# A change to a kernel

A Trainium2 kernel in Tile. Each change is traced through the code before it is run; then its result is given, and at the end why.

## The inputs

From the reference program:

~~~python
D_MODEL = 1024
BATCH = 1
SEQ = 256
DEPTH = 2
HEAD_DIM = 64
ROPE_THETA = 10000.0
NORM_EPS = 1e-6
NEG_INF = -1e30
D_FF = 4 * D_MODEL
Q_BLOCK = 128
MAX_POS_OFFSET = 4096
MLA_HEADS = 8
MLA_Q_RANK = 384
MLA_KV_RANK = 256
MLA_NOPE = 64
MLA_ROPE = 32
MLA_V = 64
DIL_CONFIGS = ((128, 1), (512, 4), (2048, 16))
DIL_GROUPS = len(DIL_CONFIGS)
DIL_HEADS = 4
DIFF_HEADS = 4
DIFF_DIM = 64
MOBA_HEADS = 8
MOBA_BLOCK = 256
MOBA_TOPK = 3
MOBA_Q_CHUNK = 32
N_EVEN = (DEPTH + 1) // 2
N_ODD = DEPTH // 2
EVEN_IN = MLA_Q_RANK + MLA_KV_RANK + MLA_ROPE + 3 * DIL_GROUPS * DIL_HEADS * HEAD_DIM
EVEN_OUT = MLA_HEADS * MLA_V + DIL_HEADS * HEAD_DIM
ODD_IN = 3 * DIFF_HEADS * 2 * DIFF_DIM + 3 * MOBA_HEADS * HEAD_DIM
ODD_OUT = DIFF_HEADS * 2 * DIFF_DIM + MOBA_HEADS * HEAD_DIM
DEPTH_2 = 1
GRID_W = 64
CTX_LEN = 256
MIX_WIDTH = D_MODEL // 2
GQA_HEADS = MIX_WIDTH // HEAD_DIM
GQA_KV_HEADS = GQA_HEADS // 4
NA_HEADS = MIX_WIDTH // HEAD_DIM
NA_WIN_ROWS = 8
N_BRANCHES = 4
def setup_inputs(seed=0):
    out = dict(first_inputs(seed))
    for name, value in second_inputs(seed + 1).items():
        if name != "x":
            out[name + "_2"] = value
    return out
def setup_inputs(seed=0):
    import zlib
    import numpy as np
    out = dict(_drawn_inputs(seed))
    spreads = {}
    factors = {'mla_q_lat_norm': 8.0,
     'mla_kv_lat_norm': 5.971,
     'mla_q_norm': 6.568,
     'mla_k_norm': 5.599,
     'dil_q_norm': 8.0,
     'dil_k_norm': 8.0,
     'diff_q_norm': 4.539,
     'diff_k_norm': 8.0,
     'diff_subln': 3.087,
     'moba_q_norm': 8.0,
     'moba_k_norm': 8.0,
     'norm1_g_2': 8.0,
     'q_norm_g_2': 8.0,
     'k_norm_g_2': 8.0,
     'na_rpb_2': 64.0,
     'conv_b_2': 64.0,
     'conv_norm_g_2': 62.477,
     'final_norm_g_2': 8.284,
     'norm2_g_2': 8.0,
     'router_bias_2': 4.167}
    for name, (base, spread) in spreads.items():
        noise = np.random.default_rng([zlib.crc32(name.encode()), seed]).standard_normal(out[name].shape)
        drawn = base * np.exp(spread * noise) if base else spread * noise
        out[name] = __import__('jax').numpy.asarray(drawn.astype(out[name].dtype))
    for name, factor in factors.items():
        out[name] = (out[name] * factor).astype(out[name].dtype)
    return out
~~~

## The kernel

This version passes the check below. Parts that the changes do not touch are left out, as marked.

~~~python
import math
from contextlib import ExitStack
import numpy as np
import concourse.bass as bass
import concourse.tile as tile
from concourse import mybir
from concourse._compat import with_exitstack
F32 = mybir.dt.float32
F32R = mybir.dt.float32r
I32 = mybir.dt.int32
AF = mybir.ActivationFunctionType
ALU = mybir.AluOpType
AX = mybir.AxisListType
PSUM = bass.MemoryType.PSUM
P = 128
EPS = 1e-6
BIG = 3.0e38
NEG = -1e30
D = 1024
S = 256
# ... lines 21 to 27 stand in the diff
PACE_DIFF = ()
PACE_MOBA = ()
PACE_MLA = ()
# ... lines 31 to 39 stand in the diff
OTHERS = 4
REST = 2
SHARE = 4
SPLIT_NORM = 1
PRE = ()
XADD = ()
ROOMS = ["hi"] * 5 + ["A5", "ada"]
FIRST_ROOMS = ["A4", "A5", "ada"] + ["hi"] * 5 + ["A2"]
AHEAD = ((0, 0, 0, 0, 1, 1, 1, 1), (1, 1, 1, 1, 1, 1, 1, 1))
EXTRA = [(), ("A4",), ("A4",), (), (), ()]
GATE = [((2,2),(1,1)), ((),()), ((2,2),(1,1)), ((),())]
FILL_FIRST = [3, 3, 0, 0, 0, 1]
FILL_DIL = [0, 2, 3, 0]
POOL_EVEN = ()
PT = 1
# ... lines 55 to 61 stand in the diff
COLS_1024 = [(0, 512), (512, 1024)]
PE_COLS = [(512, (0, 1024)), (256, (512, 1536)), (256, (768, 1792))]
def units(K, cols, inner=1):
    us = [(k0, min(k0 + 512, K), c0, c1) for c0, c1 in cols for k0 in range(0, K, 512)]
    return us if inner else sorted(us)
def even_units():
    return [(k, k + P, 0, 672) for k in range(0, D, P)] + units(D, EVEN_COLS)
def pack(w, us):
    out = []
    for k0, k1, c0, c1 in us:
        b = w[k0:k1, c0:c1].reshape((k1 - k0) // P, P, c1 - c0)
        out.append(b.transpose(1, 0, 2).reshape(-1))
    return np.concatenate(out)
GQ, GK, GV, NQ, NK, NV, FU, CU, GL = 0, 512, 640, 768, 1280, 1792, 2304, 2816, 3840
MERGE = (2, 0, 3, 1)
HALF = list(range(0, 64, 2)) + list(range(1, 64, 2))
IN2_ORDER = (
    [GK + 64 * h + d for h in range(2) for d in HALF] + list(range(GV, GV + 128))
    + [GQ + 64 * h + d for h in range(8) for d in HALF]
    + list(range(CU, CU + 1024)) + list(range(NK, NK + 512)) + list(range(NV, NV + 512))
    + list(range(NQ, NQ + 512)) + list(range(FU, FU + 512))
    + [GL + D * n + c for n in MERGE for c in range(D)]
)
IN2_COLS = [(0, 256)] + [(256 + 512 * i, 768 + 512 * i) for i in range(15)]
GAINS = [("mla_q_lat_norm", 384), ("mla_kv_lat_norm", 256), ("mla_q_norm", 96), ("mla_k_norm", 96),
         ("dil_q_norm", 64), ("dil_k_norm", 64), ("diff_q_norm", 64), ("diff_k_norm", 64),
         ("diff_subln", 128), ("moba_q_norm", 64), ("moba_k_norm", 64), ("diff_lambda", 256),
         ("q_norm_g_2", 64), ("k_norm_g_2", 64), ("router_bias_2", 16)]
GOFF = {}
_o = 0
for _n, _w in GAINS:
    GOFF[_n] = (_o, _w)
    _o += _w
NGAIN = _o
NGAIN1 = GOFF["q_norm_g_2"][0]
def constants():
    q = np.arange(P)[:, None]
    k = np.arange(S)[None, :]
    rel = q + P - k
    ok = [rel >= 0, (rel >= 0) & (rel <= 128), (rel >= 0) & (rel % 4 == 0), (rel >= 0) & (rel % 16 == 0)]
    masks = np.stack([np.where(m, 0.0, NEG) for m in ok], 1)
    t = np.arange(S)
    f = invf()[32:]
    ang = np.concatenate([np.float32(t // 64)[:, None] * f, np.float32(t % 64)[:, None] * f], 1).astype(np.float64)
    ax = np.stack([np.cos(ang), np.sin(ang)], 1).reshape(2, P, 2, 32).transpose(1, 0, 2, 3)
    parts = [
        np.eye(P),
        np.broadcast_to(invf(), (P, 48)),
        (np.arange(P)[:, None] % 32 == 0) & (np.arange(P)[:, None] // 64 == np.arange(2)[None, :]),
        masks.reshape(P, 1024),
        (np.arange(P)[:, None] < np.arange(P)[None, :]) * 1.0,
        np.broadcast_to(np.arange(P), (P, P)),
        ax.reshape(P, 128),
        np.broadcast_to(16.0 - np.arange(16), (P, 16)),
        np.arange(P)[:, None],
        np.arange(P)[:, None] % NE == np.arange(NE)[None, :],
    ]
    return np.concatenate([np.asarray(x, np.float32) for x in parts], 1)
CONST_W = 128 + 1024 + 128 + 128 + 128 + 16 + 1 + 16 + 48 + 2
def invf():
    return np.array(INVF, np.uint32).view(np.float32)
INVF = [
    0x3f800000, 0x3f3ff911, 0x3f0ff59a, 0x3ed7e89b, 0x3ea1e89b, 0x3e72d424, 0x3e361887, 0x3e088d77,
    0x3dcccccd, 0x3d99940e, 0x3d6655c3, 0x3d2cba15, 0x3d0186e2, 0x3cc24350, 0x3c91ad39, 0x3c5a7bf1,
    0x3c23d70a, 0x3bf5b9b0, 0x3bb8449c, 0x3b8a2e77, 0x3b4f3e37, 0x3b1b690d, 0x3ae91528, 0x3aaec98e,
    0x3a83126f, 0x3a44948c, 0x3a136a16, 0x39dd1726, 0x39a5cb5f, 0x3978a814, 0x393a7753, 0x390bd472,
    0x3f800000, 0x3f0ff59a, 0x3ea1e89b, 0x3e361887, 0x3dcccccd, 0x3d6655c3, 0x3d0186e2, 0x3c91ad39,
    0x3c23d70a, 0x3bb8449c, 0x3b4f3e37, 0x3ae91528, 0x3a83126f, 0x3a136a16, 0x39a5cb5f, 0x393a7753,
]
def dft():
    def cs(n):
        a = 2 * np.pi * np.outer(np.arange(n), np.arange(n)) / n
# ... lines 134 to 194 left out
    def next(self):
        k0, k1, c0, c1 = self.us[self.at]
        n = (k1 - k0) // P * (c1 - c0)
        ap = bass.AP(tensor=self.ap.tensor, offset=self.ap.offset + self.off, ap=[[n, P], [1, n]])
        self.at += 1
        self.off += n * P
        return ap, (k1 - k0) // P, c1 - c0
class Block:
# ... lines 203 to 210 left out
    def slot(self, tag, shape, dt=F32):
        return self.T(shape, tag, 1, dt)
# ... lines 213 to 221 left out
    def unit(self, st):
# ... lines 223 to 226 left out
        for k0 in range(0, kt, step):
# ... lines 228 to 234 left out
            for k in range(k1 - k0):
                his.append(hi[:, k * w:k * w + w])
                los.append(lo[:, k * w:k * w + w])
# ... lines 238 to 272 left out
    def proj(self, *args):
        for _ in self.proj_steps(*args):
            pass
    def proj_steps(self, st, K, acts, evac, tag="pj"):
# ... lines 277 to 281 left out
        for i0 in range(0, len(acts), 2):
            pss = [self.ps(tag=tag) for _ in range(2)] if len(parts) > 1 else [None] * 2
            for k0, k1 in parts:
                for i, (ah, al, t0) in list(enumerate(acts))[i0:i0 + 2]:
# ... lines 286 to 289 left out
                    if k1 == n:
                        self.late.append([0, evac(i, ps[:, :w], w)])
# ... lines 292 to 302 left out
    def native_steps(self, st, hf, evac):
# ... lines 304 to 306 left out
        for k0 in (0, 4):
            for t in range(2):
# ... lines 309 to 311 left out
                if k0:
                    self.late.append([0, evac(t, pss[t], w)])
# ... lines 314 to 321 left out
    def weave(self, main, side, gemv=(), pace=()):
        gemv, pace = iter(gemv), iter(pace)
        for _ in main:
# ... lines 325 to 327 left out
            if n:
                self.fill(n)
        for _ in side:
            pass
        self.fill(sum(gemv))
# ... lines 333 to 335 left out
    def silu_row(self, i):
        nc = self.nc
        c = self.T([P, D], "crow", 2)
        nc.sync.dma_start(c, self.A["c3"][i:i + 1].to_broadcast([P, D]))
        e = self.T([P, D], "xn")
        nc.scalar.activation(e, c, AF.Tanh, scale=0.5)
        nc.vector.scalar_tensor_tensor(c, e, 1.0, c, op0=ALU.add, op1=ALU.mult)
        nc.vector.tensor_scalar(c, c, 0.5, None, op0=ALU.mult)
        return c
    def gemv(self, *args, **kw):
        for _ in self.gemv_steps(*args, **kw):
            pass
    def later(self, *args, **kw):
        self.todo.append(self.gemv_steps(*args, **kw))
    def fill(self, n):
        with self.tc.issue_after(self.last.ins):
            for _ in range(n):
                while self.todo and next(self.todo[0], None) is None:
                    self.todo.pop(0)
    def gemv_steps(self, block, row, mod, js, tiles=(), bias=True, pool=()):
        nc = self.nc
        tiles = list(tiles)
        def load(j, wt):
            off = (block * 48 + j) * P * D
            nc.sync.dma_start(wt, bass.AP(tensor=self.A["adaT"].tensor, offset=off, ap=[[D, P], [1, D]]))
        for j, wt in zip(js, tiles):
            load(j, wt)
        for j in js:
            if tiles:
                wt = tiles.pop(0)
            else:
                wt = self.T([P, D], "ada")
                load(j, wt)
            for r, m in zip(row, mod):
                o = wt if r is row[-1] else self.T([P, D], "xn")
                if j in pool:
                    nc.gpsimd.tensor_tensor(o, wt, r, ALU.mult)
                    nc.scalar.activation(o, o, AF.Copy, accum_out=m[:, j:j + 1])
                else:
                    nc.vector.tensor_tensor_reduce(out=o, in0=wt, in1=r, scale=1.0, scalar=0.0, op0=ALU.mult,
                                                   op1=ALU.add, accum_out=m[:, j:j + 1])
            if bias and j == js[-1]:
                for m in mod:
                    s = slice(js[0], j + 1)
                    nc.vector.tensor_tensor(m[:, s], m[:, s], self.cols[:, block * 48 + js[0]:block * 48 + j + 1], ALU.add)
            yield j + 1
    def scale_cols(self, mod, j, gain):
        a = self.T([P, 8], "acol", 8)
        self.nc.vector.scalar_tensor_tensor(a, mod[:, j:j + 8], 1.0, self.cols[:, gain:gain + 8], op0=ALU.add, op1=ALU.mult)
# ... lines 385 to 413 left out
    def before_norm(self, mod, scale, gain, shift, gates):
        rows = self.row(self.scale_cols(mod, scale, gain)), self.row(mod[:, shift:shift + 8], "xn", 1)
        self.norm = self.norm_T(rows, gates)
    def norm_T(self, rows, gates):
# ... lines 418 to 427 left out
        for t, x in enumerate(self.x):
# ... lines 429 to 439 left out
            for g in range(2):
# ... lines 441 to 449 left out
                else:
                    ends.append([nc.scalar.copy(hh[:, o, v], pv), V.tensor_tensor(hl[:, o, v], pv, hh[:, o, v], ALU.subtract)])
            ends.append(())
# ... lines 453 to 562 left out
    def setup(self):
# ... lines 564 to 593 left out
        for t in range(2):
            x = self.T([P, D], f"x{t}")
            nc.sync.dma_start(x, A["x"][t * P:t * P + P])
            self.x.append(x)
# ... lines 598 to 614 left out
        self.crow0 = self.row(col, "crow")
# ... lines 616 to 640 left out
    def first_columns(self):
        nc, A = self.nc, self.A
        V = nc.vector
        tiles = [[[self.slot(s, [P, 2 * D])] for s in ("O0", "O1", "A1", "A0")]]
# ... lines 645 to 647 left out
        xnT = self.slot("A2", [P, 8, S])
# ... lines 649 to 661 left out
        tiles.append([[self.T([P, D], n, 2)] for n in ("ada", "ada", "row", "row")])
        for t in tiles[1]:
            self.pe_load(t, 256)
        us.append(self.unit(self.st))
        rooms = [self.slot(s, [P, 2, D]) for s in ("A4", "A5")]
        tiles.append([[r[:, i]] for r in rooms for i in range(2)])
        for t in tiles[2]:
            self.pe_load(t, 256)
        for (w, (c0, _)), ts in zip(PE_COLS, tiles):
# ... lines 671 to 678 left out
            for k in range(j.start, j.stop):
# ... lines 680 to 688 left out
                if len(us) < 8:
                    us.append(self.unit(self.st))
        yield
    def trig(self, pos, inv):
# ... lines 693 to 696 left out
        tt = iter(range(8))
# ... lines 698 to 705 left out
        c1, c2 = 201.0 / 128.0, float(np.float32(round((math.pi / 2 - 201 / 128) * 2 ** 22) / 2 ** 22))
        c3 = math.pi / 2 - c1 - c2
        r = a
        for c in (c1, c2, c3):
# ... lines 710 to 767 left out
    def even(self):
        nc, A = self.nc, self.A
        self.rope_room = ("xn", 1)
        mod = self.mod[0]
# ... lines 772 to 775 left out
        ck = self.slot("A1", [P, 2, 2, S], F32R)
# ... lines 777 to 796 left out
        qT, kT = self.slot("A2", [P, 8, S]), self.slot("A3", [P, 8, S])
# ... lines 798 to 832 left out
        for a, b in ((16, 24), (24, 40)):
            self.later(0, [self.crow0], [mod], range(a, b), pool=POOL_EVEN)
        dv = [self.T([P, D], n, 2) for n in ("row", "crow")]
        for c in range(2):
# ... lines 837 to 839 left out
            self.fill(FILL_FIRST[c])
        for c in range(2):
            self.proj(su, 384, [(cq[:, 0], cq[:, 1], 0), (cq[:, 0], cq[:, 1], P)], q_evac(c))
            self.fill(FILL_FIRST[2 + c])
        sk = Stream(A["ukv"], units(256, COLS_1024))
        for c in range(2):
            self.proj(sk, 256, [(ck[:, 0], ck[:, 1], 0), (ck[:, 0], ck[:, 1], P)], kv_evac(c))
            self.fill(FILL_FIRST[4 + c])
# ... lines 848 to 851 left out
        dq, dk = self.slot("A0", [P, 6, S]), self.slot("A1", [P, 6, S])
        def dilated_qk():
            for name, dst, n in (("dil_q_norm", dq, "tabq"), ("dil_k_norm", dk, "tabk")):
                tab = self.rope_tab(self.gain(name), self.cos[:, :, :32], self.sin[:, :, :32], 32, n)
                for c in range(2):
                    def f(t, ps, w):
                        return self.qk(ps, 6, tab, t, lambda d, o=dst[:, c * 3:c * 3 + 3, t * P:t * P + P]: self.to_T(o, d, 3))
                    yield from self.proj_steps(st, D, acts, f)
# ... lines 860 to 864 left out
        def dilated():
# ... lines 866 to 885 left out
            last = iter(())
            for h0 in range(0, 4, 2):
                ss = []
                for i in range(2):
                    s = self.slot(("A2", "A3", "H0", "H1")[h0 + i], [P, 2048])[:, :9 * P]
# ... lines 891 to 911 left out
                    ss.append(s)
                    yield
                    next(last, None)
                last = values(ss, h0)
            for _ in last:
                pass
        out = self.out_proj(Stream(A["even_out"], units(768, COLS_1024, 0)), 6, oT)
        self.weave(self.after_tail(dilated()), out, FILL_DIL, PACE_DIL)
        g1 = self.row(mod[:, 16:24])
        self.before_norm(mod, 32, 152, 24, GATE[0])
        out.finish(g1, self.mlp_first(0))
        self.dump("o0", oT[0][:, :6].bitcast(F32))
    def causal(self, H, qk, v, scale, oT, k0, rooms=(None, None), tag=lambda: "po"):
        nc = self.nc
        def values(ss, h0):
            pT = []
            for i in range(2):
                pT.append(self.T([P, 512], ("pt", "es")[i]))
                self.to_T(pT[i][:, :3 * P].rearrange("p (n t) -> p n t", n=3), ss[i], 3, nc.vector.tensor_copy if i else None)
                if i == 0:
                    yield
            o = self.ps(tag=tag())[:, :S]
            for b in range(2):
                for i in range(2):
                    nc.tensor.matmul(o[i * 64:i * 64 + 64, b * P:], v(h0 + i, b), pT[i][:, b * S:b * P + S],
                                     start=b == 0, stop=b == 1)
            self.split(oT[0][:, k0 + h0 // 2], oT[1][:, k0 + h0 // 2], o)
            yield
        last = iter(())
        for h0 in range(0, H, 2):
            ss = []
            for i in range(2):
                sm = self.T([P, 4], "sm", 8)
                s = self.causal_p(*qk(h0 + i), scale, sm[:, :2], rooms[i])
                nc.vector.reciprocal(sm[:, 2:], sm[:, :2])
                self.times(nc.vector, s[:, :P], sm[:, 2:3])
                self.times(nc.scalar, s[:, P:3 * P], sm[:, 3:])
                ss.append(s)
                yield
                next(last, None)
            last = values(ss, h0)
        self.tail = last
    def after_tail(self, g):
        tail = self.tail
        for _ in tail:
            next(g)
        yield from g
    def out_proj(self, st, K, oT):
        return OutProj(self, st, K, oT)
    def mlp_first(self, l):
        nc = self.nc
        self.s1 = Stream(self.A[f"w1_{l}"], units(D, [(512 * j, 512 * j + 512) for j in range(8)]))
        self.force = list(FORCE[l])
        us = [self.unit(self.s1) for _ in range(2)]
        yield
        hh, hl = self.h
        rs = []
        for t in range(2):
            v = slice(t * P, t * P + P)
            ps = self.ps()
            for k in range(8):
                wh, wl = [x[k % 4] for x in us[k // 4][:2]]
                self.mm3(ps, (hh[:, k, v], hl[:, k, v]), (wh, wl), k == 0, k == 7)
            r = self.w()
            nc.scalar.activation(r, ps, AF.Relu)
            nc.scalar.activation(r, r, AF.Square)
            rs.append(r)
            if t == 0:
                yield
        self.first = rs
    def mlp(self, l):
        nc, A = self.nc, self.A
        mod = self.mod[l]
# ... lines 985 to 992 stand in the diff
            self.todo.append(self.block2_rows())
            context = self.context()
        def second(c, ah, al):
            wh, wl = self.unit(s2)[:2]
            order = ([(k, t, j) for k in range(4) for t in range(2) for j in range(2)] if c < 7
                     else [(k, t, j) for t in range(2) for j in range(2) for k in range(4)])
            for k, t, j in order:
                v = slice(t * P, t * P + P)
                s = slice(j * 512, j * 512 + 512)
                self.mm3(acc[t][j], (ah[:, k, v], al[:, k, v]), (wh[k][:, s], wl[k][:, s]),
                         c == 0 and k == 0, c == 7 and k == 3)
        pend = None
        for c in range(8):
            if c == 0:
                next(self.begun, None)
            else:
                us = [self.unit(self.s1) for _ in range(2)]
            aa = self.slot(f"A{c % 4}", [P, 2, 4, S], F32R)
            ah, al = aa[:, 0], aa[:, 1]
            if c == 0:
                self.out_T(self.first[0], (ah, al), 0, 0)
                pend = (c, ah, al)
                self.fill(FILL[l][c])
                continue
            pss = [self.ps((P, 2, S)) for _ in range(2)]
            for k0 in range(0, 8, KO):
                if c == 1 and k0 == LAST_T:
                    self.out_T(self.first[1], pend[1:], 0, 1)
                for n in range(4):
                    ps = pss[n // 2]
                    for k in range(k0, k0 + KO):
                        wh, wl = [x[k % 4][:, n * P:n * P + P] for x in us[k // 4][:2]]
                        mm = nc.tensor.matmul
                        mm(ps[:, n % 2], wh, hh[:, k], start=k == 0 and n % 2 == 0, stop=False)
                        mm(ps[:, n % 2], wh, hl[:, k], start=False, stop=False)
                        mm(ps[:, n % 2], wl, hh[:, k], start=False, stop=k == 7 and n % 2 == 1)
            for n2, ps in enumerate(pss):
                s = slice(n2 * 2, n2 * 2 + 2)
                r = self.w().rearrange("p (n t) -> p n t", n=2)
                nc.scalar.activation(r, ps, AF.Relu)
                nc.scalar.activation(r, r, AF.Square)
                self.split(ah[:, s], al[:, s], r)
            if pend:
                second(*pend)
            pend = (c, ah, al)
            self.fill(FILL[l][c])
            if l == 1:
                for _ in range(CONTEXT[c]):
                    next(context, None)
        g2 = self.row(mod[:, 40:48])
        self.before_norm(self.mod[l + 1], 8, 160 + 16 * l, 0, GATE[2 * l + 1])
        second(*pend)
        ev = self.add_gated(g2)
        for t in range(2):
            for j in range(2):
                ev(j)(t, acc[t][j], 512)
            next(self.norm)
# ... lines 1050 to 1059 stand in the diff
        mod = self.mod[1]
        st = Stream(A["odd_in"], units(D, ODD_COLS))
        lam_init = 0.8 - 0.6 * math.exp(-0.3)
        lv = self.gain("diff_lambda")
        lam = self.T([P, 3], "lam")
        for i in range(2):
            j = self.w()
            nc.vector.tensor_tensor_reduce(out=j[:, :64], in0=lv[:, i * 128:i * 128 + 64], in1=lv[:, i * 128 + 64:i * 128 + 128], scale=1.0,
                                           scalar=0.0, op0=ALU.mult, op1=ALU.add, accum_out=lam[:, i:i + 1])
        nc.scalar.activation(lam[:, :2], lam[:, :2], AF.Exp)
        nc.vector.scalar_tensor_tensor(lam[:, 2:], lam[:, 1:2], -lam_init, lam[:, 0:1], op0=ALU.add, op1=ALU.subtract)
        def qk_(names, qk):
            for name, dst, n in ((names[0], qk[:, 0], "tabq"), (names[1], qk[:, 1], "tabk")):
                tab = self.rope_tab(self.gain(name), self.cos[:, :, :32], self.sin[:, :, :32], 32, n)
                def f(t, ps, w):
                    return self.qk(ps, 8, tab, t, lambda d, o=dst[:, :, t * P:t * P + P]: self.to_T(o, d, 4))
                yield from self.native_steps(st, self.hf, f)
        def val(v):
            def g(t, ps, w):
                nc.scalar.copy(v[:, t], ps)
            yield from self.native_steps(st, self.hf, g)
        q1, v1 = self.slot("A0", [P, 2, 4, S]), self.slot("A1", [P, 2, 512])
        q2, v2 = self.slot("A2", [P, 2, 4, S]), self.slot("A3", [P, 2, 512])
        oT = (self.slot("O0", [P, 8, S], F32R), self.slot("O1", [P, 8, S], F32R))
        def difference():
            o_ps = [self.ps(tag="po") for _ in range(2)]
            def finish(t):
                ov = o_ps[t].rearrange("p (h d) -> p h d", h=4)
                r = self.head_rstd(ov, 4, 128)
                nc.vector.tensor_scalar(r, r, 1.0 - lam_init, None, op0=ALU.mult)
                o = self.w()
                o3 = o.rearrange("p (h d) -> p h d", h=4)
                nc.vector.tensor_tensor(o3, ov, self.bc(r, [P, 4, P], 2), ALU.mult)
                nc.vector.tensor_tensor(o3, o3, self.bc(self.gain("diff_subln"), [P, 4, P], 1), ALU.mult)
                return lambda: self.out_T(o, oT, 0, t)
            def values(hd, p):
                pT = self.T([P, 512], "pt")
                self.to_T(pT[:, :3 * P].rearrange("p (n t) -> p n t", n=3), p, 3)
                for t in range(2):
                    for b in range(t + 1):
                        nc.tensor.matmul(o_ps[t][:, hd * P:hd * P + P], pT[:, (t + b) * P:(t + b) * P + P], v1[:, b, hd * P:hd * P + P],
                                         start=b == 0, stop=b == t)
                yield
                if hd == 3:
                    ends = [finish(t) for t in range(2)]
                    for _ in range(REST):
                        yield
                    for f in ends:
                        f()
                        yield
            last = iter(())
            for hd in range(4):
                ps = []
                sums = self.T([P, 2, 2], "fsum", 4)
                for m in range(2):
                    q, k = [q1[m * 64:m * 64 + 64, i, hd] for i in range(2)]
                    ps.append(self.causal_p(q, k, 0.125, sums[:, m]))
                    yield
                    if m == 0:
                        next(last, None)
                ri = self.T([P, 2, 2], "fri", 4)
                nc.vector.reciprocal(ri, sums)
                nc.vector.tensor_scalar(ri[:, 1], ri[:, 1], lam[:, 2:], None, op0=ALU.mult)
                for t, (a, b) in enumerate(((0, P), (P, 3 * P))):
                    nc.vector.tensor_scalar(ps[1][:, a:b], ps[1][:, a:b], ri[:, 1, t:t + 1], None, op0=ALU.mult)
                    nc.vector.scalar_tensor_tensor(ps[0][:, a:b], ps[0][:, a:b], ri[:, 0, t:t + 1], ps[1][:, a:b], op0=ALU.mult, op1=ALU.add)
                last = values(hd, ps[0])
            self.tail = last
        half = lambda x, h: x[h % 2 * 64:h % 2 * 64 + 64, h // 2]
        difference_on = [True]
        def whole(main):
            yield from main
            yield from self.tail
        def difference_whole():
            yield from whole(difference())
            difference_on.pop()
        moba = whole(self.causal(8, lambda h: (half(q2[:, 0], h), half(q2[:, 1], h)), lambda h, n: v2[:, n, h * 64:h * 64 + 64],
                                 0.125, oT, 4, ("H0", "H1"), lambda: "pj" if difference_on else "po"))
        def side():
            yield from qk_(("moba_q_norm", "moba_k_norm"), q2)
# ... lines 1140 to 1151 stand in the diff
        g1 = self.row(mod[:, 16:24])
        self.before_norm(mod, 32, 168, 24, GATE[2])
        out.finish(g1, self.mlp_first(1))
        self.dump("o1", oT[0].bitcast(F32))
    def proj_T(self, st, hs, evac, step):
        nc = self.nc
        us = [self.unit(st) for _ in range(2)]
        for n0 in range(0, 4, 2):
            one = len(hs) == 1 and PT
            pss = [self.ps() for _ in range(1 if one else 2)]
            for k0 in (0, 4):
                for n in (n0, n0 + 1):
                    for i, (hh, hl) in enumerate(hs):
                        j = n - n0 if one else i
                        ps = pss[0 if one else n - n0]
                        o = ps[:, j * S:j * S + S]
                        for k in range(k0, k0 + 4):
                            wh, wl = [x[k % 4][:, n * P:n * P + P] for x in us[k // 4][:2]]
                            nc.tensor.matmul(o, wh, hh[:, k], start=k == 0 and (j == 0 or not PT), stop=False)
                            nc.tensor.matmul(o, wh, hl[:, k], start=False, stop=False)
                            nc.tensor.matmul(o, wl, hh[:, k], start=False, stop=k == 7 and j == (1 if one else len(hs) - 1))
                    if k0 and step == 1:
                        evac(n, pss[n - n0])
                        yield
            if step == 2:
                for n in (n0, n0 + 1):
                    evac(n, pss[0][:, (n - n0) * S:(n - n0) * S + S] if one else pss[n - n0][:, :S])
                yield
    def context(self):
        nc = self.nc
        ac = self.scale_cols(self.modc, 8, 176)
        xc = self.slot("A5", [P, 2, D])
        nc.sync.dma_start(xc, self.A["ctx"].rearrange("(t p) d -> p t d", p=P))
        ssc = self.T([P, 2, 2], "ssc")
        for t in range(2):
            for j in range(2):
                junk = self.w()
                nc.scalar.activation(junk, xc[:, t, j * 512:j * 512 + 512], AF.Square, accum_out=ssc[:, t, j:j + 1])
        g = self.norm_cols([xc[:, 0], xc[:, 1]], ssc, ac, self.modc[:, 0:8], "A4", "O")
        self.hc = next(g)
        yield from g
    def mixer(self):
        nc, A = self.nc, self.A
        V = nc.vector
        mod, hc = self.mod[2], self.hc
        h = self.h
        acts = [(h[0], h[1], 0), (h[0], h[1], P)]
        four = acts + [(hc[0], hc[1], 0), (hc[0], hc[1], P)]
        st = Stream(A["in2"], units(D, IN2_COLS))
        tq = self.rope_tab(self.gain("q_norm_g_2"), self.acos, self.asin, 32, "tabq")
        tk = self.rope_tab(self.gain("k_norm_g_2"), self.acos, self.asin, 32, "tabk")
        gkT = self.slot("A0", [P, 2, 2, 512], F32R)
        gqT = self.slot("A4", [P, 8, S], F32R)
        room = self.slot("A3", [P, 2, D])
        gv, nqT = room[:, 0, :512].rearrange("p (b n) -> p b n", b=4), room[:, 1].rearrange("p (n t) -> p n t", n=4)
        def keys(i, d):
            both = self.w(512, F32R).rearrange("p (x h c d) -> p x h c d", x=2, h=2, c=2)
            src = self.bc(d[:, :P].rearrange("p (h d) -> p h d", h=2), [P, 2, 2, 64], 2)
            self.split(both[:, 0], both[:, 1], src)
            self.to_T(gkT[:, :, :, i * P:i * P + P].rearrange("p x h t -> p (x h) t"), both.rearrange("p x h c d -> p (x h c d)").bitcast(F32), 4)
        def f(i, ps, w):
            i = (i + 2) % 4
            nc.scalar.copy(gv[:, i], ps[:, P:])
            return self.qk(ps[:, :P], 2, tk if i < 2 else self.gain("k_norm_g_2"), i, lambda d: keys(i, d))
        self.proj(st, D, four[2:] + four[:2], f)
        def queries(t, d):
            both = self.T([P, 8, 2, 64], "xn", dt=F32R)
            self.split(both[:, :, 0], both[:, :, 1], d.rearrange("p (h d) -> p h d", h=8))
            both = both.rearrange("p h x d -> p (h x d)").bitcast(F32)
            for g in range(2):
                self.to_T(gqT[:, g * 4:g * 4 + 4, t * P:t * P + P], both[:, g * 512:g * 512 + 512], 4, lambda o, i: nc.scalar.mul(o, i, 0.125))
# ... lines 1223 to 1226 left out
        def attend(scores, v, y):
# ... lines 1228 to 1239 left out
            last = iter(())
            for h0 in range(0, 8, 2):
                if h0 % 4 == 0:
                    o_ps = self.ps(tag="po")
                for t in range(2):
                    ss = []
                    for i in range(2):
# ... lines 1247 to 1252 left out
                        ss.append(s)
# ... lines 1254 to 1256 left out
            for _ in last:
                pass
# ... lines 1259 to 1286 left out
        nkT = self.slot("A1", [P, 4, 512])
        zz = self.slot("A2", [P, 2, 4, S])
        z, za = zz[:, 0], zz[:, 1]
        nvs, us = [], []
        def others():
            def f(n, ps):
                nc.scalar.mul(za[:, n], ps, 0.5)
            yield from self.proj_T(st, [h], f, 2)
# ... lines 1295 to 1298 left out
            yield from self.proj_T(st, [h], f, 2)
            ready.append(1)
            def f(n, ps):
                nc.scalar.copy(nkT[:, n], ps)
            yield from self.proj_T(st, [h, hc], f, 1)
            def f(i, ps, w):
                held.append(ps)
                if i:
                    if not nvs:
                        nvs.append(self.slot("O0", [P, 4, 512]))
# ... lines 1309 to 1312 left out
            yield from self.proj_steps(st, D, four[2:] + four[:2], f)
            def f(n, ps):
                nc.scalar.mul(nqT[:, n], ps, 0.125)
            yield from self.proj_T(st, [h], f, 2)
            us.append(self.slot("O1", [P, 2, 512]))
            def f(t, ps, w):
                nc.scalar.copy(us[0][:, t], ps)
            yield from self.proj_steps(st, D, acts, f)
# ... lines 1321 to 1335 left out
        for _ in range(OTHERS):
            next(side)
        self.flush()
        fills = iter(FILL_GQA)
        for _ in attend(gqa, lambda h, b: gv[:, b, h // 4 * 64:h // 4 * 64 + 64], y0):
            self.fill(next(fills, 0))
            for _ in range(EARLY_CONV if ready else 0):
                next(cv, None)
            next(side, None)
        for _ in side:
            pass
        nv, u = nvs[0], us[0]
        y2, y1 = [self.slot(s, [P, 2, 4, S], F32R) for s in ("A4", "A0")]
        fl = self.load(A["dft"][:, :1024]).rearrange("p (t f) -> p t f", t=2)
        fg = self.load(A["dft"][:, 1024:])
        for g in range(4):
            ps = self.ps()
            for t in range(2):
                nc.tensor.matmul(ps, u[:, t, g * P:g * P + P], fl[:, t], start=t == 0, stop=t == 1)
            a = self.w()
            nc.scalar.copy(a, ps)
            p2 = self.ps()
            nc.tensor.matmul(p2[:, :S], fg[:, :P], a[:, :S], start=True, stop=False)
            nc.tensor.matmul(p2[:, :S], fg[:, P:2 * P], a[:, S:], start=False, stop=True)
            self.split(y2[:, 0, g], y2[:, 1, g], p2[:, :S])
        def normed(y):
            sq = self.T([P, D], "xn")
            sqv = sq.rearrange("p (c t) -> p c t", c=4)
            nc.scalar.activation(sqv, conv, AF.Square)
            ps = self.ps()
            for t in range(2):
                for n in range(4):
                    nc.tensor.matmul(ps[:, t:t + 1], sqv[:, n, t * P:t * P + P], self.ones[:, :1], start=n == 0, stop=n == 3)
            rc = self.T([P, 2], "rc")
            V.tensor_copy(rc, ps[:, :2])
            self.inv_sqrt(rc, rc, 512)
            r = self.ps()[:, :S]
            for t in range(2):
                nc.tensor.transpose(r[:, t * P:t * P + P], rc[:, t:t + 1].to_broadcast([P, P]), self.ident)
            for n in range(4):
                V.scalar_tensor_tensor(conv[:, n], conv[:, n], self.cols[:, 196 + n:197 + n], r, op0=ALU.mult, op1=ALU.mult)
            e = self.T([P, D], "xn")
            ev = e.rearrange("p (c t) -> p c t", c=4)
            nc.scalar.activation(ev, conv, AF.Tanh, scale=0.5)
            V.scalar_tensor_tensor(conv, ev, 1.0, conv, op0=ALU.add, op1=ALU.mult)
            self.split(y[:, 0], y[:, 1], conv, 0.5)
        sb = Stream(A["branch"], units(512, COLS_1024) * 4)
        m = self.slot("O1", [P, 2, D])
        def merge(n, y):
            for j in range(2):
                es = []
                def f(t, ps, w):
                    e = self.T([P, 512], "es")
                    nc.scalar.activation(e, ps, AF.Tanh, scale=0.5)
                    es.append(e)
                yield from self.proj_steps(st, D, acts, f)
                def f(t, ps, w):
                    v = m[:, t, j * 512:j * 512 + 512]
                    if n == 2:
                        V.scalar_tensor_tensor(v, es[t], 1.0, ps, op0=ALU.add, op1=ALU.mult)
                    else:
                        V.scalar_tensor_tensor(es[t], es[t], 1.0, ps, op0=ALU.add, op1=ALU.mult)
                        V.tensor_tensor(v, v, es[t], ALU.add)
                    if n == 1:
                        self.out_T(v, mT, j * 4, t, 0.5)
                self.proj(sb, 512, [(y[:, 0], y[:, 1], 0), (y[:, 0], y[:, 1], P)], f)
                yield
        def merges():
            yield from merge(2, y2)
            yield from merge(0, y0)
            for _ in cv:
                pass
            y3 = self.slot("A4", [P, 2, 4, S], F32R)
            normed(y3)
            yield
            yield from merge(3, y3)
        side = merges()
        fills = iter(FILL_NA)
        for _ in attend(na, lambda h, b: nv[:, b, h * 64:h * 64 + 64], y1):
            for _ in range(CONV):
                next(cv, None)
            self.fill(next(fills, 0))
            next(side, None)
# ... lines 1419 to 1428 stand in the diff
        so = Stream(A["out2"], units(D, COLS_1024))
        ev = self.add_gated(g1, False)
        self.before_route()
        for j in range(2):
            def f(t, ps, w):
                ev(j)(t, ps, w)
                s = slice(j * 512, j * 512 + 512)
                o = self.xT[:, j * 4:j * 4 + 4, t * P:t * P + P]
                self.to_T(o, self.x[t][:, s], 4, self.copied)
                with self.behind(self.last_copy):
                    self.square(t, j)
                V.tensor_tensor(self.h2[:, t, s], self.x[t][:, s], self.ar[:, s], ALU.mult)
                self.logits(t, range(4 * j, 4 * j + 4))
            self.proj(so, D, [(mT[0], mT[1], 0), (mT[0], mT[1], P)], f)
            if j == 0:
                self.sg = Stream(A["gu"], units(D, COLS_1024) * 16)
                self.units0 = [self.expert_unit(self.sg) for _ in range(2)]
    def copied(self, out, in_):
        self.last_copy = self.nc.scalar.copy(out, in_)
    def before_route(self):
        nc = self.nc
        V = nc.vector
        mod = self.mod[2]
        a2 = self.scale_cols(mod, 32, 184)
        self.ar, self.br = [self.row(c, "crow") for c in (a2, mod[:, 24:32])]
        wr = self.load(self.A["router"])[:, :P].rearrange("p (k e) -> p k e", k=8)
        few = self.T([P, D], "row", 2)
        self.wr = few[:, 640:768].rearrange("p (k e) -> p k e", k=8)
        V.tensor_tensor(self.wr, wr, self.bc(a2, [P, 8, NE], 2), ALU.mult)
        self.small = lambda i, n: few[:, 64 * i:64 * i + n]
        self.small2 = lambda i, n: few[:, 64 * i:64 * i + 2 * n].rearrange("p (t e) -> p t e", t=2)
        ps = self.ps()
        for k in range(8):
            nc.tensor.matmul(ps[:NE, :1], wr[:, k], mod[:, 24 + k:25 + k], start=k == 0, stop=k == 7)
        bw, self.rb = self.small(8, 1), self.small(7, NE)
        nc.scalar.copy(bw[:NE], ps[:NE, :1])
        ps = self.ps()
        nc.tensor.matmul(ps[:, :NE], bw[:NE].to_broadcast([NE, P]), self.ident[:NE, :NE], start=True, stop=True)
        nc.scalar.copy(self.rb, ps[:, :NE])
        self.xT = self.slot("H0", [P, 8, S])
        self.h2 = self.slot("A3", [P, 2, D])
        self.lps = None
    def logits(self, t, ks):
        if self.lps is None:
            self.lps = self.ps()
        for k in ks:
            self.nc.tensor.matmul(self.lps[:, t * NE:t * NE + NE], self.xT[:, k, t * P:t * P + P], self.wr[:, k],
                                  start=k == 0 and t == 0, stop=k == 7 and t == 1)
    def route(self, rs):
        nc = self.nc
        V = nc.vector
        ps = self.lps
        c = [0]
        room = self.T([P, 512], "es")
        def t(n=NE):
            c[0] += 2 * n
            return room[:, c[0] - 2 * n:c[0]].rearrange("p (t e) -> p t e", t=2)
        def by4(v):
            return v.rearrange("p t (g e) -> p (t g) e", e=4)
        def flat(v):
            return v.rearrange("p t e -> p (t e)")
        L = t()
        for i in range(2):
            V.scalar_tensor_tensor(L[:, i], ps[:, i * NE:(i + 1) * NE], rs[i], self.rb, op0=ALU.mult, op1=ALU.add)
        self.anchor = [nc.scalar.activation(L, L, AF.Exp, scale=-1.0)]
        yield
        V.tensor_scalar(L, L, 1.0, None, op0=ALU.add)
        sc = t()
        V.reciprocal(sc, L)
        sel = t()
        V.tensor_tensor(sel, sc, self.bc(self.gain("router_bias_2"), [P, 2, NE], 1), ALU.add)
        g4 = by4(sel)
# ... lines 1501 to 1527 left out
    def moe(self):
# ... lines 1529 to 1535 left out
        rs.append(self.rstd_x(self.ssx, 1))
# ... lines 1537 to 1560 left out
        def rest():
# ... lines 1562 to 1573 left out
            return self.row(self.mod[2][:, 40:48]), topi
# ... lines 1575 to 1583 left out
    def expert_unit(self, st):
        his, los = [], []
        ap, kt, w = st.next()
        for k0 in range(0, kt, 2):
# ... lines 1588 to 1598 left out
            for k in range(2):
                his.append(hi[:, k * w:k * w + w])
                los.append(lo[:, k * w:k * w + w])
        return his, los
    def experts(self, hh, hl, rk, cnt, gp, rp, own, rest):
# ... lines 1604 to 1662 left out
        def up(p, side, pre=()):
            ACT[p] = []
            for i in range(2):
                ab = []
                for j in range(2):
# ... lines 1668 to 1678 left out
                    ab.append(ps)
# ... lines 1680 to 1684 left out
                ACT[p].append(ea)
# ... lines 1686 to 1698 left out
        def gates():
            later.extend(rest())
            yield
        later = []
        for p in range(8):
            side = [[] for _ in range(8)]
            if p > 1:
                g = scatter(p - 2)
                side[0].append(g)
                side[1].append(g)
            if p > 0:
                g = turn(p - 1)
                side[2].append(g)
                side[3].append(g)
            pre = [[] for _ in range(8)]
            if p == 0:
# ... lines 1715 to 1720 left out
                side[1].append(gates())
# ... lines 1722 to 1730 left out
        for _ in scatter(6):
            pass
        for _ in turn(7):
            pass
        ev = self.add_gated(later[0])
# ... lines 1736 to 1744 left out
        return later
    def final(self):
        nc = self.nc
        g = self.load(self.A["final_g"].to_broadcast([P, D]))
        xn = self.slot("A2", [P, 2, D])
# ... lines 1750 to 1753 left out
        with self.behind(self.added, self.powed):
            rs.append(self.rstd_x(self.ssx, 1))
# ... lines 1756 to 1765 left out
    def run(self, upto=99):
        self.late = []
        self.force = []
        self.todo, self.gate, self.extra, self.turn = [], [], (), -1
# ... lines 1770 to 1772 left out
        self.mod = [self.T([P, 48], f"mod{i}") for i in range(3)]
        self.modc = self.T([P, 48], "modc")
# ... lines 1775 to 1782 left out
class OutProj:
# ... lines 1784 to 1802 left out
    def finish(self, g, then):
        self.b.begun = then
        for _ in self.steps:
            pass
# ... lines 1807 to 1819 left out
def kernel(**inputs):
    import concourse.bacc as bacc
    from concourse.bass_utils import run_bass_kernel_spmd
# ... lines 1823 to 1832 left out
~~~

## The check

Each version is built for the chip and then run in the instruction-level simulator with its race detector on. The run must end, and the outputs must be finite and agree with the reference within bounds. A version can fail by a data race, a semaphore race, a deadlock, NaN or inf, wrong values, a read of memory that it has not written, or a refusal by the build. The simulator fills memory that was never written with NaN and refuses most reads of bytes that still belong to an earlier tile. Tile gives a tile its slot at its first write; tiles of one tag take their slots in the order in which the code first writes them, while other ready work may be reordered; a deadlock over slots is found when the kernel is built.

## Change 1, to the kernel above

~~~diff
--- before.py
+++ after.py
@@ -21,7 +21,8 @@
 NE = 16
 EVEN_COLS = [(672 + 384 * i, 1056 + 384 * i) for i in (4, 5, 0, 1, 2, 3)]
 ODD_COLS = [(512 * i, 512 * i + 512) for i in range(6)]
-FILL = [[6] * 8, [4, 4, 4, 4, 4, 4, 0, 0]]
+FILL = [[6] * 8, [4, 4, 4, 4, 4, 4, 4, 4]]
+FILL_ODD = [0] + [1] * 20
 LAST_T = 4
 FORCE = [("A1", "A2"), ("A1", "A2")]
 LATE = [4]*6
@@ -31,9 +32,9 @@
 PACE_DIL = ()
 RAWS = ["raw"] * 4 + ["xn", "crow", "crow"]
 NRAW = 12
-CONV = 3
+CONV = 1
 TAPS = 3
-EARLY_CONV = 1
+EARLY_CONV = 2
 NATIVE = ("raw", "hi", "lo") * 4 + ("hi", "lo")
 ROPE_POOL = 1
 R_POOL = 0
@@ -55,7 +56,8 @@
 SPLIT_K = 1
 KO = 4
 CONTEXT = [0] * 6 + [2, 2]
-FILL_GQA = [3,2,2,1,2,2,2,1,2,2,2,2,0,2,2,0,4]
+FILL_GQA = []
+FILL_MERGE = [4, 4]
 FILL_NA = []
 NORM = ((0, 0), (0, 0))
 FILL_EVEN = [4, 2, 1, 2, 0, 0, 3, 2]
@@ -985,8 +987,8 @@
         hh, hl = self.h
         s2 = Stream(A[f"w2_{l}"], units(512, [(0, D)]) * 8)
         acc = [[self.ps(tag="pj"), self.ps(tag="pj")], [self.ps(tag="pj"), self.ps(tag="po")]]
-        self.later(l, [self.crow0], [mod], range(40, 48))
         if l == 0:
+            self.later(0, [self.crow0], [mod], range(40, 48))
             for a, b in ((0, 16), (16, 24), (24, 40)):
                 self.later(1, [self.crow0], [self.mod[1]], range(a, b))
         else:
@@ -1050,10 +1052,14 @@
         next(self.norm)
     def block2_rows(self):
         mod = self.mod[2]
-        cc, c2 = self.silu_row(2), self.silu_row(1)
-        yield from self.gemv_steps(2, [cc, c2], [self.modc, mod], range(0, 16))
-        for a, b in ((16, 24), (24, 40), (40, 48)):
-            yield from self.gemv_steps(2, [c2], [mod], range(a, b))
+        cc = self.silu_row(2)
+        yield from self.gemv_steps(2, [cc, self.c2], [self.modc, mod], range(0, 16))
+        for a, b in ((24, 40), (40, 48)):
+            yield from self.gemv_steps(2, [self.c2], [mod], range(a, b))
+    def odd_rows(self):
+        yield from self.gemv_steps(1, [self.crow0], [self.mod[1]], range(40, 48))
+        self.c2 = self.silu_row(1)
+        yield from self.gemv_steps(2, [self.c2], [self.mod[2]], range(16, 24))
     def odd(self):
         nc, A = self.nc, self.A
         self.rope_room = ("row", 2)
@@ -1140,12 +1146,16 @@
             yield from val(v2)
             self.flush()
             yield from moba
+        fills = iter(FILL_ODD)
+        self.todo.append(self.odd_rows())
         for g in (qk_(("diff_q_norm", "diff_k_norm"), q1), val(v1)):
             for _ in g:
-                pass
+                self.fill(next(fills, 0))
         side = side()
         for _ in difference_whole():
             next(side, None)
+            self.fill(next(fills, 0))
+        self.fill(99)
         out = self.out_proj(Stream(A["odd_out"], units(D, COLS_1024, 0)), 8, oT)
         for _ in moba:
             next(out, None)
@@ -1419,10 +1429,10 @@
         for g in (cv, side):
             for _ in g:
                 pass
+        mT = (self.slot("A1", [P, 8, S], F32R), self.slot("A2", [P, 8, S], F32R))
+        for _, n in zip(merge(1, y1), FILL_MERGE):
+            self.fill(n)
         self.fill(99)
-        mT = (self.slot("A1", [P, 8, S], F32R), self.slot("A2", [P, 8, S], F32R))
-        for _ in merge(1, y1):
-            pass
         for i, y in enumerate((y0, y1, y2)):
             self.dump(f"y{i}", y[:, 0].bitcast(F32))
         g1 = self.row(mod[:, 16:24])
~~~

### Trace

**Step 1. The hunks in order.**
- Constants: `FILL[1]` becomes eight 4s, `FILL_ODD` is new, `CONV` goes 3 to 1, `EARLY_CONV` 1 to 2, `FILL_GQA` becomes `[]`, `FILL_MERGE = [4, 4]` is new. These set how many gemv columns (tag "ada", sometimes "xn") and convolution steps are traced where.
- `mlp`: `later(... range(40, 48))` is now queued only for l == 0.
- `block2_rows`: makes only `cc`, takes `self.c2`, and drops columns 16..24 of `mod[2]`.
- `odd_rows`: `mod[1]` columns 40..48, then `self.c2` in "crow", then `mod[2]` columns 16..24.
- `odd`: queues `odd_rows`, fills during the projections and the difference attention, then calls `fill(99)`.
- `mixer`: `mT` (A1, A2) is named before the fill, and `merge(1, y1)` is driven by `zip(..., FILL_MERGE)`, followed by `fill(99)`.

**Step 2. Are block 1's columns complete when read?** In `mlp(0)` the queue holds 8 + 16 + 8 + 16 = 48 columns, and `FILL[0]` supplies 6 × 8 = 48. So `mod[1][0:40]` is traced before `before_norm(self.mod[1], ...)`. Columns 40..48 come from `odd_rows`. Its 16 columns end no later than `self.fill(99)` in `odd`, whatever number of yields the projections give. The read `g2 = self.row(mod[:, 40:48])` comes in `mlp(1)`, after that. The last column adds the bias over `m[:, s]` with `s = slice(js[0], j + 1)`. Closed by the `fill(99)`.

**Step 3. Block 2's columns.** In `mlp(1)` the queue starts empty and `block2_rows` is appended. Fills of 4 at c = 0..3 give columns 0..15 for both `modc` and `mod[2]`, with the bias at column 15. Fills at c = 4..7 give columns 24..39. Context first steps at c = 6, after `self.fill(FILL[l][c])` of that trip, when 28 columns exist; it reads `modc[:, 8:16]` and `modc[:, 0:8]`. `before_norm(self.mod[2], 8, ...)` comes after c = 7, at 32 columns. `mod[2][16:24]` was written in `odd`, ahead of the mixer's `g1`. Eight columns, 40..47, remain. All intervals are covered.

**Step 4. Who writes `self.c2`, and does "crow" have room?** `odd_rows` assigns it, and the `fill(99)` in `odd` guarantees that before `block2_rows` runs. "crow" has two slots. `crow0` holds one, last read at column 47 of block 1. The `dv` crow tile of `even` is over, so `c2` can take the other. `cc` follows after all reads of `crow0`, so it takes that slot. Then `cc` and `c2` fill both, as the earlier version also had in this stretch. `before_route` asks for two "crow" rows after the mixer's last `fill(99)`, when `c2` has no reader left. Whether left-out lines of the helpers that `odd` calls use "crow" is not visible. No printed line of `odd` does.

**Step 5. Gemv operands.** `tensor_tensor_reduce` reads `wt` and `self.c2`, both SBUF [P, D] fp32, and writes `wt` and one column. For `[self.c2]`, `r is row[-1]` holds, so no "xn" is taken; for `[cc, self.c2]`, `cc` uses "xn" and `c2` uses `wt`. The forms match the existing calls. `silu_row` takes "xn" within `odd`; the previous norm was finished by the last `next(self.norm)` of `mlp(0)`, and the next shift row comes after `fill(99)`. Nothing here holds the slot.

**Step 6. `CONV`, `EARLY_CONV` and the empty `FILL_GQA`.** `next(fills, 0)` yields 0, so `range(0)` traces nothing. Fewer convolution steps in the na loop are made up by `for _ in cv` in `merges` before `normed(y3)`, and again by `for g in (cv, side)`. The early steps wait for `ready`. The generator's body is left out, so its slots stay unjudged.

**Step 7. Does moving `mT` matter?** The calls only name A1 and A2; a slot is given at the first write, in `self.out_T(v, mT, j * 4, t, 0.5)`. `nkT` (A1) and `zz` (A2) have had their attention and convolution readers traced by then. The move by itself changes nothing.

**Step 8. Does `zip(merge(1, y1), FILL_MERGE)` exhaust `merge`?** `zip` pulls `merge` first, then the list. The list has two entries, so at most three pulls reach `merge`, and the third resumption is discarded when the list ends. `merge` runs to its end only if it yields no more than twice. Its own `yield` occurs once for each j, which makes 2. In addition there is `yield from self.proj_steps(st, D, acts, f)` once for each j.

The yields of `proj_steps` lie in lines 292 to 302, left out. Its use shows them: `proj` iterates it, `dilated_qk` has no other source of steps, and in `others` it is one of the interleaved step sources. At least one yield for K = 1024 is a strong inference from its uses, though the number is unseen.

**Step 9. Run it with the smallest such count, one.**
- Pull 1: j = 0, the gate projection, pauses in `proj_steps`; fill 4 (columns 40..43).
- Pull 2: j = 0 continues, `self.proj(sb, 512, ...)` runs, and `out_T(v, mT, 0, t, 0.5)` writes `mT[:, 0:4]`; yield; fill 4 (44..47).
- Pull 3: j = 1, the gate projection pauses at its yield; `zip` finds no third number and stops.

The j = 1 branch projection and `out_T(v, mT, 4, t, 0.5)` are never traced. With more yields per call the stop falls earlier, possibly inside j = 0. `self.fill(99)` advances only `self.todo`, and nobody resumes this `merge`. `late` entries already made may be flushed, but the second `f` of j = 1 was never called.

**Step 10. What reads the missing half?** `self.proj(so, D, [(mT[0], mT[1], 0), (mT[0], mT[1], P)], f)` has K = 1024, so it takes k = 0..7 of both tiles. Columns `mT[:, 4:8]` of A1 and A2 have no write under those tiles; the bytes are those left by `nkT` and `zz`. The matmul's SBUF operand read is therefore of bytes that still belong to an earlier tile. If j = 0 is also cut off, `mT` has no write at all. No semaphore or order could supply these data.

**Step 11. Weighing.** The column accounting, `c2`'s lifetime and the moved slots close. The truncated `merge` is independent of schedule, and is met at the mixer's output projection, before any wrong value could reach an output. The one doubt is whether `proj_steps` yields at all here; were it to yield never, `merge` would give exactly two steps and complete. The forecast is a read of unwritten or stale tile bytes in `mT`.

Verdict before the run: it reads memory that it has not written, or goes out of bounds (chance of passing: 10 in 100).

### Result

The version read memory that it had not written, or went out of bounds.

~~~text
RuntimeError: Attempt to read data for sbuf tensor A1_1895_9742 (id: 1514) accessed memory that's potentially conflicting with
  - A1_1442_7245 (line 212, id: 1183)
~~~

## Trying a fix

Steps 8 to 10 found this. The message refuses a read of `A1_1895_9742`, which fits `mT[0]`, because of bytes held by `A1_1442_7245`, likely `nkT`. A repair must resume `merge(1, y1)` until it ends, whatever the length of `FILL_MERGE`, keeping its interleaved fills.

~~~diff
--- before.py
+++ after.py
@@ -1431,6 +1431,7 @@
                 pass
         mT = (self.slot("A1", [P, 8, S], F32R), self.slot("A2", [P, 8, S], F32R))
-        for _, n in zip(merge(1, y1), FILL_MERGE):
-            self.fill(n)
+        fills = iter(FILL_MERGE)
+        for _ in merge(1, y1):
+            self.fill(next(fills, 0))
         self.fill(99)
         for i, y in enumerate((y0, y1, y2)):
~~~

The loop now ends only with `merge`, so both values of j reach their branch projection and `out_T`, and all eight column groups of `mT` are written. `next(fills, 0)` keeps the two fills of 4, and `fill(99)` takes any rest. The total of gemv columns is unchanged. What remains is a slot conflict in left-out code, or a fault in the reordered convolution steps that the first message hid; the printed accounts of "crow" and the columns speak against it. Chance of passing: 85 in 100.

The patched version passed the check.

The pass confirms that `merge(1, y1)` now runs to its end and that nothing else stood in the way of the check; the patched version was not run on a chip. It does not show how often `proj_steps` yields. The patch cures the fault and gives up nothing: the two fills of 4 and the early `mT` line stay. Taking the earlier tile for `nkT` remains a guess, marked as likely.

## Why change 1 failed

Python's `zip` ends with its shortest argument, and a generator that nobody resumes traces none of its remaining instructions. Before the change, a plain `for` loop with `pass` ran `merge(1, y1)` to its end, so no list could cut it short.

The rule on stale bytes is the checker's; the truncation follows from the code. A chip would be harmed too: the matmul would multiply leftover bytes (not run).

The trace in hindsight. Steps 8 to 10 decided it. The counts hold on recount: 48 columns for `mlp(0)`, 32 of 40 by the last fill of `mlp(1)`, eight left, three advances. The failing run and the pass of the patch together settle step 8's open doubt: `proj_steps` does yield here, since otherwise `merge` would have completed in both versions and both would have traced the same instructions. How often per call remains unprinted; step 9 chose one as the smallest case. Step 6 left the convolution's slots unjudged; the patched version passed with the new `CONV` and `EARLY_CONV`, so they brought no fault that the check sees. Step 10's naming of `nkT` is likely, as the message shows only an A1 tile.

To carry over. When a plain loop over a step generator becomes a `zip` with a list of fill counts, count the generator's yields, nested ones included, against the list's length; a shorter list silently drops the remaining writes.
